# A change to a kernel

A Trainium2 kernel in raw Bass. Each change is traced through the code before it is run; then its result is given, and at the end why.

## The inputs

From the reference program:

~~~python
D_MODEL = 1024
BATCH = 1
SEQ = 1024
DEPTH = 1
DEC_BATCH = 1
DEC_SEQ = 32
PAST_LEN = 512
CHUNK = 64
N_META = 16
Q_BLOCK = 128
META_PAD = Q_BLOCK - N_META
RET_HEADS = 4
RET_QK_DIM = D_MODEL // 8
RET_V_DIM = D_MODEL // 4
RET_QK_W = RET_HEADS * RET_QK_DIM
RET_V_W = RET_HEADS * RET_V_DIM
FOX_HEADS = 8
FOX_DIM = D_MODEL // 8
FOX_W = FOX_HEADS * FOX_DIM
D_FF = 4 * D_MODEL
ROPE_BASE = 10000.0
EPS = 1e-6
NEG_INF = -1e30
IN_SIZES = (RET_QK_W, RET_QK_W, RET_V_W, RET_V_W, FOX_W, FOX_W, FOX_W, FOX_HEADS, D_MODEL, D_MODEL)
IN_W = 2 * RET_QK_W + 2 * RET_V_W + 3 * FOX_W + FOX_HEADS + 2 * D_MODEL
kernel_name = "hybrid_retention_fox_stream_step"
_drawn_inputs = setup_inputs
def setup_inputs(seed: int = 0) -> dict:
    key = jax.random.key(seed)
    ks = jax.random.split(key, 20)
    nrm = jax.random.normal
    x_prompt = nrm(ks[0], (BATCH, SEQ, D_MODEL), jnp.float32)
    x_sample = nrm(ks[1], (DEC_BATCH, DEC_SEQ, D_MODEL), jnp.float32)
    state_ret = 0.3 * nrm(ks[2], (DEPTH, DEC_BATCH, RET_HEADS, RET_QK_DIM, RET_V_DIM), jnp.float32)
    cache_fox_k = nrm(ks[3], (DEPTH, DEC_BATCH, PAST_LEN, FOX_HEADS, FOX_DIM), jnp.float32)
    cache_fox_v = nrm(ks[4], (DEPTH, DEC_BATCH, PAST_LEN, FOX_HEADS, FOX_DIM), jnp.float32)
    b_forget = jnp.linspace(1.0, 5.0, FOX_HEADS, dtype=jnp.float32)[None, :] + 0.1 * nrm(ks[5], (DEPTH, FOX_HEADS), jnp.float32)
    cache_fox_logf = jax.nn.log_sigmoid(
        b_forget[:, None, None, :] + 0.5 * nrm(ks[6], (DEPTH, DEC_BATCH, PAST_LEN, FOX_HEADS), jnp.float32))
    meta_tokens = nrm(ks[7], (N_META, D_MODEL), jnp.float32)
    norm1_g = 1.0 + 0.02 * nrm(ks[8], (DEPTH, D_MODEL), jnp.float32)
    w_in = nrm(ks[9], (DEPTH, D_MODEL, IN_W), jnp.float32) * D_MODEL ** -0.5
    q_norm_g = 1.0 + 0.02 * nrm(ks[10], (DEPTH, FOX_DIM), jnp.float32)
    k_norm_g = 1.0 + 0.02 * nrm(ks[11], (DEPTH, FOX_DIM), jnp.float32)
    ret_gn_g = 1.0 + 0.02 * nrm(ks[12], (DEPTH, RET_V_W), jnp.float32)
    w_ret_out = nrm(ks[13], (DEPTH, RET_V_W, D_MODEL), jnp.float32) * RET_V_W ** -0.5
    w_fox_out = nrm(ks[14], (DEPTH, FOX_W, D_MODEL), jnp.float32) * FOX_W ** -0.5
    w_o = nrm(ks[15], (DEPTH, D_MODEL, D_MODEL), jnp.float32) * D_MODEL ** -0.5
    norm2_g = 1.0 + 0.02 * nrm(ks[16], (DEPTH, D_MODEL), jnp.float32)
    w_ff1 = nrm(ks[17], (DEPTH, D_MODEL, D_FF), jnp.float32) * D_MODEL ** -0.5
    w_ff2 = nrm(ks[18], (DEPTH, D_FF, D_MODEL), jnp.float32) * D_FF ** -0.5
    return {"x_prompt": x_prompt, "x_sample": x_sample, "state_ret": state_ret,
            "cache_fox_k": cache_fox_k, "cache_fox_v": cache_fox_v, "cache_fox_logf": cache_fox_logf,
            "meta_tokens": meta_tokens, "norm1_g": norm1_g, "w_in": w_in, "b_forget": b_forget,
            "q_norm_g": q_norm_g, "k_norm_g": k_norm_g, "ret_gn_g": ret_gn_g,
            "w_ret_out": w_ret_out, "w_fox_out": w_fox_out, "w_o": w_o, "norm2_g": norm2_g,
            "w_ff1": w_ff1, "w_ff2": w_ff2}
def setup_inputs(seed=0):
    import zlib
    import numpy as np
    out = dict(_drawn_inputs(seed))
    spreads = {}
    factors = {'q_norm_g': 186.898, 'ret_gn_g': 22.17, 'norm2_g': 9.279}
    for name, (base, spread) in spreads.items():
        noise = np.random.default_rng([zlib.crc32(name.encode()), seed]).standard_normal(out[name].shape)
        drawn = base * np.exp(spread * noise) if base else spread * noise
        out[name] = __import__('jax').numpy.asarray(drawn.astype(out[name].dtype))
    for name, factor in factors.items():
        out[name] = (out[name] * factor).astype(out[name].dtype)
    return out
~~~

## The kernel

This version passes the check below. Parts that the changes do not touch are left out, as marked.

~~~python
from contextlib import ExitStack
import concourse.bass as bass
from concourse import mybir
F32 = mybir.dt.float32
F32R = mybir.dt.float32r
ALU = mybir.AluOpType
ACT = mybir.ActivationFunctionType
AX = mybir.AxisListType
P = 128
D = 1024
KC = D // P
SEQ = 1024
NT = SEQ // P
NS = 32
NM = 16
NPAST = 512
NC = NPAST // P
TOUT = SEQ + NS
TALL = TOUT + NM
TPAD = (NT + 1) * P
NQ = NT + 1
FH = 8
RH = 4
RV = 256
EPS = 1e-6
SCALE = float(P) ** -0.5
NEG = -1e30
W_RQ, W_RV, W_RG, W_FQ, W_FK, W_FV, W_FF, W_GA, W_GB = 0, 1024, 2048, 3072, 4096, 5120, 6144, 6152, 7176
UNIT = 1024
NB = 2
def hybrid_step(nc, x_prompt, x_sample, state_ret, cache_k, cache_v, cache_logf, meta, norm1_g, w_in,
# ... lines 32 to 35 left out
    def sb(name, shape, dt=F32, stack=ctx):
        return stack.enter_context(nc.sbuf_tensor(name, shape, dt))
    def sem(name):
        return ctx.enter_context(nc.semaphore(name))
    def wait(eng, s, value):
        if not isinstance(value, int) or value > 0:
            eng.wait_ge(s, value)
# ... lines 43 to 64 left out
    def dram(name, shape, dt=F32):
        return nc.dram_tensor(name, shape, dt, kind="Internal").ap()
# ... lines 67 to 86 left out
    stat = sb("stat", [P, 8, 18])
# ... lines 88 to 92 left out
    def arena(sizes):
        with ExitStack() as s:
            return [sb(n, shape, dt, s) for n, shape, dt in sizes]
    xt, xn, g1, xsq = arena([("x_rows", [P, NQ, D], F32), ("xn_rows", [P, 2, D], F32), ("norm1_bc", [P, D], F32), ("x_squares", [P, 2, D], F32)])
    lfc, cosT, sinT, rows, gq, gk, lf, cst, crow, lfr, nchl, junk = arena([
        ("lf_tmp", [FH, 2, TALL], F32), ("cos", [P, TALL], F32), ("sin", [P, TALL], F32),
        ("strip_rows", [P, 2, NQ, 256], F32), ("gq_bc", [P, P], F32), ("gk_bc", [P, P], F32), ("logf_T", [FH, TALL], F32),
        ("cumsum", [FH, TALL + NPAST], F32), ("cache_lf_rows", [P, NC, FH], F32),
        ("logf_rows", [P, NQ, FH], F32), ("negc_hl", [FH, 2, SEQ + NM + NPAST + NS], F32R), ("row_squares", [P, 18, P], F32)])
# ... lines 102 to 126 left out
    pd = ctx.enter_context(nc.psum_tensor("ps_dense", [P, NB, 512], F32))
    pt = ctx.enter_context(nc.psum_tensor("ps_turn", [P, 2, 512], F32))
    ps = ctx.enter_context(nc.psum_tensor("ps_scores", [P, 3 * 512], F32))
    po = ctx.enter_context(nc.psum_tensor("ps_out", [P, 512], F32))
# ... lines 131 to 134 left out
    bank_free = sem("dense_read")
# ... lines 136 to 141 left out
    a_root = sem("root_ready")
# ... lines 143 to 150 left out
        def __init__(self, first, step=0, i=None):
            self.first, self.step, self.i = first, step, i
        def __add__(self, k):
            return At(self.first + k, self.step, self.i)
        def __sub__(self, k):
            return self + (-k)
        def mod(self, m):
            assert self.i is None or self.step % m == 0
            return self.first % m
        def times(self, m, plus=0):
            return At(self.first * m + plus, self.step * m, self.i).v
        def over(self, m):
            assert self.i is None or self.step % m == 0
            return At(self.first // m, self.step // m, self.i)
        @property
        def v(self):
            return self.first if self.i is None else self.i * self.step + self.first
    STRIPS = 16
    U_STRIP, N_STRIP = 1, 3
    U_TURN, N_TURN = U_STRIP + 2 * STRIPS, N_STRIP + NQ * STRIPS
    U_GB, N_GB = U_TURN + 3 * FH, N_TURN + 9 * FH
    U_FOX, N_FOX = U_GB + 8, N_GB + 24
    U_RET, N_RET = U_FOX + 8, N_FOX + 24
    U_WO, N_WO = U_RET + 8, N_RET + 24
    U_MLP, N_MLP = U_WO + 8, N_WO + 4 * NQ
    G_N = 36
    U_END = U_MLP + 64
    A_NORM1 = 2 * NQ
    A_FOX, A_RET, A_M, A_NORM2 = A_NORM1 + 8, A_NORM1 + 16, A_NORM1 + 24, A_NORM1 + 24 + 2 * NQ
    ST_STRIP = 48
    ST_TURN = ST_STRIP * STRIPS
    ST_GB = ST_TURN + 64 * FH
    ST_RET = ST_GB + 16 * 8
    def ring(u):
        return 1 + (u.first - U_TURN) % 3 if U_TURN <= u.first < U_GB else u.mod(4)
    def load_unit(sp, u, src):
        wait(sp, w_lo_s, (u - 1).v)
        k = src.shape[1]
        sp.dma_start(raw[:, u.mod(2), :].rearrange("p (k m) -> p k m", k=k), src).then_inc(w_in_s[u.mod(2)], 16)
    def split_hi(act, u, n):
        act.wait_ge(w_in_s[u.mod(2)], At(u.first // 2, u.step // 2, u.i).times(16, 16))
        wait(act, mm_done, n.v)
        nc.scalar.copy(wh[:, ring(u), :], raw[:, u.mod(2), :]).then_inc(w_hi_s, 1)
    def split_lo(dve, u):
        dve.wait_ge(w_hi_s, (u + 1).v)
        nc.vector.tensor_tensor(wl[:, ring(u), :], raw[:, u.mod(2), :], wh[:, ring(u), :],
                                ALU.subtract).then_inc(w_lo_s, 1)
# ... lines 198 to 210 left out
    def turned_step(pe, n, us, c, w, **kw):
        turned_piece(pe, n, us, c, w, 0, parts=1, **kw)
    def strip_step(pe, n, u, i):
        wait(pe, bank_free, (n - 1).v)
        for k in range(KC):
            us = (u + k // 4).mod(4)
            a, b = (x[:, us, 256 * (k % 4):256 * (k % 4) + 256] for x in (wh, wl))
            t = slice(i * P, i * P + P)
            for q, (lhs, rhs) in enumerate(((xh, b), (xl, a), (xh, a))):
                mm = nc.tensor.matmul(pd[:, n.mod(NB), 0:256], lhs[:, k, t], rhs,
                                      start=(k == 0 and q == 0), stop=(k == KC - 1 and q == 2))
        mm.then_inc(mm_done, 1)
    def strip_src(w, c):
        return [w[:, 4 * j:4 * j + 4, c] for j in range(2)]
    def link(dve, ins, chain):
        ins.then_inc(dch, 1)
        chain[0] = chain[0] + 1
        dve.wait_ge(dch, chain[0].v)
    def root_start(dve, src, w, inv, chain):
        link(dve, nc.vector.tensor_scalar(stat[:, 1, 0:w], src, inv, EPS, ALU.mult, ALU.add), chain)
    def root_end(dve, w, scale, chain):
        v, r, rr, e, t, o = stat[:, 1, 0:w], stat[:, 2, 0:w], stat[:, 3, 0:w], stat[:, 4, 0:w], stat[:, 6, 0:w], stat[:, 5, 0:w]
        link(dve, nc.vector.reciprocal(rr, r), chain)
        link(dve, nc.vector.tensor_tensor(e, rr, rr, ALU.mult), chain)
        link(dve, nc.vector.tensor_tensor(t, e, v, ALU.mult), chain)
        link(dve, nc.vector.tensor_scalar(e, t, -0.5, 1.5, ALU.mult, ALU.add), chain)
        link(dve, nc.vector.scalar_tensor_tensor(o, rr, scale, e, ALU.mult, ALU.mult), chain)
    def turn_rows_pe(pe, rows_ap, i, a_base, norm_base):
        pe.wait_ge(v_norm, norm_base + i + 1)
        for g in range(2):
            wait(pe, a_lo, a_base + max(2 * i + g - 1, 0))
            for c in range(4):
                mm = nc.tensor.transpose(pt[:, g, c * P:c * P + P],
                                         rows_ap[:, i % 2, (4 * g + c) * P:(4 * g + c + 1) * P], ident[:])
            mm.then_inc(t_done[g], 1)
    def act_cols(x, i, g):
        return x[:, 4 * g:4 * g + 4, i * P:i * P + P]
    def turn_rows_act(act, i, t_base):
        for g in range(2):
            act.wait_ge(t_done[g], t_base[g] + i + 1)
            nc.scalar.copy(act_cols(xh, i, g), pt[:, g, :].rearrange("p (c t) -> p c t", c=4)).then_inc(a_hi, 1)
    def turn_rows_dve(dve, i, h_base, l_base=None):
        for g in range(2):
            dve.wait_ge(a_hi, h_base + 2 * i + g + 1)
            nc.vector.tensor_tensor(act_cols(xl, i, g), pt[:, g, :].rearrange("p (c t) -> p c t", c=4),
                                    act_cols(xh, i, g), ALU.subtract).then_inc(a_lo, 1)
    def att_groups():
        out = []
        for q in range(6):
            out.append((-1, q, len(out) % 2))
        for j in range(NT):
            blocks = list(range(j + 1)) + [NT]
            for b in range(0, len(blocks), 4):
                out.append((j, blocks[b:b + 4], len(out) % 2))
        out.append((NT, list(range(NC + 1)), len(out) % 2))
        return out
    GROUPS = att_groups()
    PER_BANK = [sum(g[2] == b for g in GROUPS) for b in range(2)]
    T_ATT = [NQ + 1, NQ + 1]
    T_NORM2 = [T_ATT[b] + FH * PER_BANK[b] for b in range(2)]
    T_FIN = [T_NORM2[b] + NQ for b in range(2)]
    def nth(g):
        return sum(x[2] == GROUPS[g][2] for x in GROUPS[:g])
    def step_groups(j):
        return [g for g in range(len(GROUPS)) if GROUPS[g][0] == j]
    NKEY = SEQ + NM
    def turn_prologue(q):
        if q < 2:
            return [(qrow[:, 4 * q + x, :], x * P, P) for x in range(4)], [(qT[:, 512 * q:512 * q + 512], 0, 512)]
        if q < 4:
            z = q - 2
            return ([(krow[:, 4 * z + x, :], x * P, P) for x in range(4)],
                    [(kT[:, NM + 512 * z:NM + 512 * z + 512], 0, 512)])
        if q == 4:
            return ([(kcrow[:, 0, :], 0, P), (qsrow[:], P, NS), (kmrow[:], P + 32, NM), (ksrow[:], P + 64, NS)],
                    [(kcT[:, 0:P], 0, P), (qT[:, SEQ:TOUT], P, NS), (kT[:, 0:NM], P + 32, NM),
                     (kT[:, NKEY:NKEY + NS], P + 64, NS)])
        return [(kcrow[:, x + 1, :], x * P, P) for x in range(3)], [(kcT[:, P:], 0, 3 * P)]
    def prob_block(j, b):
        if j == NT:
            return b * P, (P if b < NC else NS)
        return (0, NM) if b == NT else (NM + b * P, P)
# ... lines 293 to 313 left out
    ATT = FH * 9
    E0, O0 = 1, 1
    CH = [(TOUT, NM)] + [(i * P, P) for i in range(NT)] + [(SEQ, NS)]
    NCH = len(CH)
    D_GQ, D_COL = P, 2 * P
    C_KP, C_KM, C_KS, C_GP, C_GS = range(5)
    RT_GROUPS = [(e, [(e, 4 * z + x, P) for x in range(4)]) for e in range(2) for z in range(2)]
# ... lines 321 to 324 left out
    strip_ok = sem("strip_ready")
    ssq2 = sem("strip_ssq")
# ... lines 327 to 346 left out
    def _(sp):
# ... lines 348 to 358 left out
        def strip_units(u, c):
            for j in range(2):
                load_unit(sp, u + j, win[:, 4 * j:4 * j + 4, c])
# ... lines 362 to 371 left out
        for kind in range(1, 4):
# ... lines 373 to 375 left out
        def load_qk(h):
            hc = bass.ds(h.times(P), P)
            for dst, src in ((qrow[:], pq[NM:, hc].rearrange("(i p) d -> p i d", p=P)), (qsrow[:], sq[:, hc]),
                             (krow[:], pk[NM:, hc].rearrange("(i p) d -> p i d", p=P)), (kmrow[:], pk[0:NM, hc]),
                             (ksrow[:], sk[:, hc]), (kcrow[:], ck[:, hc].rearrange("(i p) d -> p i d", p=P))):
                sp.dma_start(dst, src).then_inc(ld_qk, 16)
        def load_v(h):
            hc = bass.ds(h.times(P), P)
            for dst, src in ((vrow[:], pv[NM:, hc].rearrange("(i p) d -> p i d", p=P)), (vmrow[:], pv[0:NM, hc]),
                             (vsrow[:], sv[:, hc]), (vcrow[:], cv[:, hc].rearrange("(i p) d -> p i d", p=P))):
                sp.dma_start(dst, src).then_inc(ld_v, 16)
            row = negc[:, bass.ds(h.v, 1), :].rearrange("a b n -> a (b n)")
            sp.dma_start(ncr[0:2, :].bitcast(F32), row.bitcast(F32)).then_inc(ld_n, 16)
        def turn_unit(h, q):
            load_unit(sp, At(U_TURN + 3 * h.first + q, 3 * h.step, h.i),
                      win[:, :, bass.ds(h.times(P, (W_RQ, W_RG, W_GA)[q]), P)])
# ... lines 392 to 400 left out
        def next_head(h):
            turn_unit(h + 1, 0)
            turn_unit(h + 1, 1)
            sp.wait_ge(s_done, h.times(9, 1))
            load_qk(h + 1)
            turn_unit(h + 1, 2)
            sp.wait_ge(o_done, h.times(9, 9))
            load_v(h + 1)
# ... lines 409 to 412 left out
        def branch_unit(x):
            w, q = ((win, x), (wfo, x - 8), (wro, x - 16))[x // 8]
            c = q * P + (W_GB if w is win else 0)
            load_unit(sp, At(U_GB + x), w[:, :, c:c + P])
        def load_gate(x, kind):
            sp.wait_ge(bank_free, N_FOX + 3 * (x - 1))
            sp.dma_start(stage[:, x % 2, 0:TOUT], gates[3 * (x % 8) + kind]).then_inc(g_in[x % 2], 16)
        def load_ret_qk(r):
            for dst, src in ((rqT[:], rot[r]), (rkT[:], rot[RH + r]), (dec[:], c_decay[r])):
                sp.dma_start(dst, src).then_inc(ld_r, 16)
        def load_ret_v(r):
            c = slice(r * RV, r * RV + RV)
            for dst, src in ((rvrow[:], prv[NM:, c].rearrange("(i p) d -> p i d", p=P)), (rvm[:], prv[0:NM, c]),
                             (rvs[:], srv[:, c])):
                sp.dma_start(dst, src).then_inc(ld_rv, 16)
        def load_ret_gate(r):
            for dst, src in ((s0s[:], st_in[r]), (rgT[:, 0, :], gates[6 * r]), (rgT[:, 1, :], gates[6 * r + 3])):
                sp.dma_start(dst, src).then_inc(ld_s, 16)
# ... lines 431 to 494 left out
        sp.wait_ge(h_st, 32)
        sp.wait_ge(bank_free, N_MLP + 8 * G_N)
        def hload(i):
            n = P if i < NT else NS
            sp.dma_start(hback[0:n, i % 2, :], hrow[i * P:i * P + n, :]).then_inc(hb_in[i % 2], 16)
# ... lines 500 to 513 left out
    def _(pool):
        nc.gpsimd.memset(xt[:, NT, :], 0.0).then_inc(pad_ok, 1)
        def store_strip(s, prompt, sample, c, normed, n=None):
            if normed:
                pool.wait_ge(strip_ok, (s + 1).v)
            else:
                pool.wait_ge(bank_free, (n + NQ).v)
            src = rows[:, s.mod(2)]
            pool.dma_start(prompt[NM:, c].rearrange("(i p) d -> p i d", p=P), src[:, 0:NT, :]).then_inc(stored, 16)
            pool.dma_start(sample[:, c], src[0:NS, NT, :]).then_inc(stored, 16)
            pool.dma_start(prompt[0:NM, c], src[NS:NS + NM, NT, :]).then_inc(stored, 16)
            pool.wait_ge(stored, s.times(ST_STRIP, ST_STRIP))
        def store_logf():
            pool.wait_ge(nc_ok, 1)
            pool.dma_start(negc.rearrange("a h n -> h a n").bitcast(F32), nchl[:].bitcast(F32)).then_inc(lf_st, 16)
            pool.wait_ge(lf_r, 1)
            pool.dma_start(plf[NM:, :].rearrange("(i p) h -> p i h", p=P), lfr[:, 0:NT, :]).then_inc(lf_st, 16)
            pool.dma_start(slf, lfr[0:NS, NT, :]).then_inc(lf_st, 16)
            pool.dma_start(plf[0:NM, :], lfr[NS:NS + NM, NT, :]).then_inc(lf_st, 16)
            pool.wait_ge(lf_st, 64)
# ... lines 534 to 536 left out
        for kind, (p_rows, s_rows) in ((1, (pk, sk)), (2, (pv, sv)), (3, (prv, srv))):
# ... lines 538 to 543 left out
        def row_of(x, h, m=1, k=0):
            return x[bass.ds(h.times(m, k), 1)].rearrange("a p n -> (a p) n")
        with pool.Fori(0, FH // 2) as i:
            for b in range(2):
# ... lines 548 to 550 left out
                pool.wait_ge(stored, h.times(64, ST_TURN + 16))
                pool.wait_ge(bank_free, h.times(9, N_TURN + 6))
                pool.dma_start(row_of(gates, h, 3, 0), stage[:, 1 - b, 0:TOUT]).then_inc(stored, 16)
                pool.wait_ge(stored, h.times(64, ST_TURN + 32))
                pool.wait_ge(o_read, h.times(9, O0 + 9))
                pool.dma_start(row_of(foxT, h), fst[:]).then_inc(stored, 16)
                pool.wait_ge(stored, h.times(64, ST_TURN + 48))
                pool.wait_ge(bank_free, h.times(9, N_TURN + 9))
                pool.dma_start(row_of(gates, h, 3, 1), stage[:, b, 0:TOUT]).then_inc(stored, 16)
                pool.wait_ge(stored, h.times(64, ST_TURN + 64))
        nc.gpsimd.memset(yraw[:, NT, :], 0.0)
        nc.gpsimd.memset(bns[:, NT, :], 1.0).then_inc(yz_ok, 1)
        def ret_head(r, gb):
            def store_gb(q):
                pool.wait_ge(bank_free, r.times(12, N_GB + 3 * q + 3))
                pool.dma_start(row_of(gates, r, 12, 3 * q + 2), stage[:, q % 2, 0:TOUT]).then_inc(stored, 16)
                pool.wait_ge(stored, r.times(64, ST_GB + 16 * q + 16))
# ... lines 568 to 586 left out
        nc.gpsimd.memset(hsb[:, NT, :], 0.0).then_inc(hz_ok, 1)
        pool.wait_ge(bank_free, N_MLP)
        pool.dma_start(hrow[0:SEQ, :].rearrange("(i p) d -> p i d", p=P), hsb[:, 0:NT, :]).then_inc(h_st, 16)
        pool.dma_start(hrow[SEQ:, :], hsb[0:NS, NT, :]).then_inc(h_st, 16)
        pool.wait_ge(h_st, 32)
    @block.tensor
    def _(pe):
# ... lines 594 to 598 left out
        for j, (c, w) in enumerate(T3):
            turned_step(pe, At(j), 0, c, w)
        def strip(u, n):
            pe.wait_ge(w_lo_s, (u + 2).v)
            for i in range(NQ):
                strip_step(pe, n + i, u, i)
        def logf_turns():
            pe.wait_ge(small_in, 96)
            for c in range(NC):
                mm = nc.tensor.transpose(pt[0:FH, 0, c * P:c * P + P], crow[:, c, :], ident[:])
            mm.then_inc(t_done[0], 1)
            pe.wait_ge(lf_ok, 1)
            for i in range(NQ):
                w = P if i < NT else NS + NM
                mm = nc.tensor.transpose(pt[0:w, 1, FH * i:FH * i + FH], lf[:, i * P:i * P + w], ident[0:FH, 0:FH])
            mm.then_inc(t_done[1], 1)
# ... lines 615 to 618 left out
        for kind in range(1, 4):
# ... lines 620 to 623 left out
        def tgroup(h, g):
            j, blocks, bank = GROUPS[g]
            pe.wait_ge(t_read[bank], h.times(PER_BANK[bank], T_READ0[bank] + nth(g)))
            if j < 0:
                for src, c, n in turn_prologue(blocks)[0]:
                    mm = nc.tensor.transpose(pt[:, bank, c:c + n], src, ident[0:n, 0:n])
            else:
                for x, b in enumerate(blocks):
                    c, k = prob_block(j, b)
                    m, o = (NS, P + (x - 1) * NS) if j == NT and x else (P, x * P)
                    mm = nc.tensor.transpose(pt[0:k, bank, o:o + m], prob[0:m, j % 2, c:c + k], ident[0:m, 0:m])
            mm.then_inc(t_done[bank], 1)
        def turned_before(h, g):
            for b in range(2):
                pe.wait_ge(t_read[b], h.times(PER_BANK[b], T_READ0[b] + sum(x[2] == b for x in GROUPS[:g])))
# ... lines 639 to 661 left out
        def turn_probs(h, j):
            pe.wait_ge(p_done, h.times(9, j + 1))
            for g in step_groups(j)[:2]:
                tgroup(h, g)
# ... lines 666 to 684 left out
        def piece(h, p):
            x, j = p // 9, p // 3 % 3
            c, w = (T3 if x == 0 else O3)[j]
            u = At(U_TURN + 3 * h.first + x, 3 * h.step, h.i)
            if p % 9 == 0:
                pe.wait_ge(w_lo_s, (u + 1).v)
            turned_piece(pe, At(N_TURN + 9 * h.first + p // 3, 9 * h.step, h.i), ring(u), c, w, p % 3)
# ... lines 692 to 711 left out
        def ret_a(r, c):
            c0, m = CH[c]
            if c:
                pe.wait_ge(r_ad, r.times(NCH, c))
                nc.tensor.matmul(ps[0:m, 0:m], rkT[:, c0:c0 + m], rqT[:, c0:c0 + m], start=True, stop=True)
            nc.tensor.transpose(pt[0:m, 0, 0:P], rkT[:, c0:c0 + m], ident[:]).then_inc(r_a, 1)
        def ret_b(r, c):
            c0, m = CH[c]
# ... lines 720 to 726 left out
            else:
                st = s0s if c == NCH - 1 else state
                nc.tensor.matmul(ps[0:m, 512:512 + RV], sTd[0:m, c % 2, 0:m], v, start=True, stop=False)
                nc.tensor.matmul(ps[0:m, 512:512 + RV], qg[:, c % 2, 0:m], st[:], start=False, stop=True).then_inc(r_b, 1)
        def ret_piece(r, p):
            x, (c, w) = p // 9, O3[p // 3 % 3]
            if p % 9 == 0:
                pe.wait_ge(w_lo_s, r.times(4, U_GB + x + 1))
            turned_piece(pe, At(N_GB + 12 * r.first + p // 3, 12 * r.step, r.i), (U_GB + x) % 4, c, w, p % 3)
# ... lines 736 to 778 left out
        with pe.Fori(0, 8) as g:
# ... lines 780 to 783 left out
            for q in range(4):
# ... lines 785 to 787 left out
                for m in range(2):
                    for j, (c, w) in enumerate(O3):
                        turned_step(pe, At(N_MLP + 12 + 6 * q + 3 * m + j, G_N, g), (U_MLP + q) % 4, c, w,
                                    hi=uh, lo=ul, kc=4, m0=m * P)
        pe.wait_ge(bank_free, N_MLP + 8 * G_N)
        for i in range(NQ):
            w = P if i < NT else NS
# ... lines 795 to 801 left out
    def _(act):
        for i in range(NQ):
            act.wait_ge(x_in[i], 16 if i < NT else 32)
            wait(act, a_ssq, i - 1)
            nc.scalar.activation(xsq[:, i % 2, :], xt[:, i, :], ACT.Square, accum_out=stat[:, 0, i:i + 1]).then_inc(a_ssq, 1)
        act.wait_ge(dch, CH_ROOT1)
        nc.scalar.activation(stat[:, 2, 0:NQ], stat[:, 1, 0:NQ], ACT.Sqrt).then_inc(a_root, 1)
        for i in range(NQ):
            turn_rows_act(act, i, (0, 0))
        split_hi(act, At(0), At(0))
        split_hi(act, At(1), At(0))
        split_hi(act, At(2), At(0))
        act.wait_ge(lf_raw, 1)
        nc.scalar.activation(lfc[:, 0, :], lfc[:, 1, :], ACT.Exp, scale=-1.0).then_inc(e_done, 1)
        act.wait_ge(e_done, 1)
        nc.scalar.activation(lfc[:, 1, :], lfc[:, 0, :], ACT.Ln, bias=1.0).then_inc(lf_e, 1)
        def logf_rows():
            act.wait_ge(t_done[1], NQ + 1)
            nc.scalar.copy(lfr[:, 0:NT, :], pt[:, 1, 0:NT * FH].rearrange("p (i h) -> p i h", h=FH)).then_inc(t_read[1], 1)
            nc.scalar.copy(lfr[0:NS + NM, NT, :], pt[0:NS + NM, 1, NT * FH:NQ * FH]).then_inc(lf_r, 1)
        def strip(s, u, n, squares):
            for j in range(2):
                split_hi(act, u + 2 + j, n)
            if squares:
                for i in range(NQ):
                    act.wait_ge(bank_free, (n + i + 1).v)
                    for e in range(2):
                        ins = nc.scalar.activation(junk[:, 2 * i + e, :], rows[:, s.mod(2), i, e * P:e * P + P], ACT.Square,
                                                   accum_out=stat[:, 0, 2 * i + e:2 * i + e + 1])
                ins.then_inc(ssq2, 1)
                act.wait_ge(ssq_v, (s + 1).v)
                nc.scalar.activation(stat[:, 2, :], stat[:, 1, :], ACT.Sqrt).then_inc(a_root, 1)
        for s in range(4):
            strip(At(s), At(U_STRIP + 2 * s), At(N_STRIP + NQ * s), True)
            if s == 0:
                logf_rows()
        for kind in range(1, 4):
            with act.Fori(0, 2) as i:
                for s in range(2):
                    strip(At(4 * kind + s, 2, i), At(U_STRIP + 8 * kind + 2 * s, 4, i),
                          At(N_STRIP + NQ * (4 * kind + s), 2 * NQ, i), kind == 1)
        def exps(h, j):
            act.wait_ge(m_done, h.times(9, j + 1))
            m, n = (P, NM + P * (j + 1)) if j < NT else (NS, NPAST + NS)
            nc.scalar.activation(prob[0:m, j % 2, 0:n], ps[0:m, 0:n], ACT.Exp, bias=mx[0:m, j % 2:j % 2 + 1],
                                 accum_out=lsum[0:m, j % 2:j % 2 + 1]).then_inc(e_done, 1)
        def reads(h, gs):
            for g in gs:
                if GROUPS[g][2] == 1:
                    act.wait_ge(t_done[1], h.times(PER_BANK[1], T_ATT[1] + nth(g) + 1))
                    read_group(lambda o, i_: nc.scalar.copy(o, i_), g).then_inc(t_read[1], 1)
        def turn_split(h, x):
            split_hi(act, At(U_TURN + 3 * h.first + x, 3 * h.step, h.i),
                     At(N_TURN + 9 * h.first + 3 * x - 6, 9 * h.step, h.i))
        with act.Fori(0, FH // 2) as i:
            for b in range(2):
                h = At(b, 2, i)
                turn_split(h, 2)
                reads(h, range(6))
                exps(h, 0)
                for j in range(1, 9):
                    exps(h, j)
                    if j in (2, 5):
                        turn_split(h, 3 if j == 2 else 4)
                    reads(h, step_groups(j - 1))
                reads(h, step_groups(8))
        def open_gate(x, i=None, step=0):
            act.wait_ge(g_in[x % 2], At(16 * (x // 2 + 1), 8 * step, i).v)
            nc.scalar.activation(stage[:, x % 2, 0:TOUT], stage[:, x % 2, 0:TOUT], ACT.Sigmoid).then_inc(g_ok, 1)
        def ret_head(r, fox):
            def split(x):
                split_hi(act, At(U_GB + 4 * r.first + x, 4, r.i), At(N_GB + 12 * r.first + 3 * x - 6, 12, r.i))
            if fox:
                open_gate(0, r.i, 4)
            split(2)
            if fox:
                open_gate(1, r.i, 4)
            act.wait_ge(ld_s, r.times(48, 48))
            nc.scalar.activation(rgT[:], rgT[:], ACT.Silu).then_inc(r_g, 1)
            split(3)
            if fox:
                open_gate(2, r.i, 4)
            split(4)
            act.wait_ge(r_v, r.times(1, 1))
            nc.scalar.activation(stat[:, 2, 0:NQ], stat[:, 1, 0:NQ], ACT.Sqrt).then_inc(a_root, 1)
            if fox:
                open_gate(3, r.i, 4)
# ... lines 889 to 909 left out
        for s in range(4):
            for j in range(2):
                split_hi(act, At(U_WO + 2 * s + 2 + j), At(N_WO + NQ * s))
        act.wait_ge(bank_free, N_MLP)
        for i in range(NQ):
            wait(act, a_ssq, NQ + i - 1)
            nc.scalar.activation(hsq[:, i % 2, :], hsb[:, i, :], ACT.Square, accum_out=stat[:, 0, i:i + 1]).then_inc(a_ssq, 1)
        act.wait_ge(r_v, RH + 1)
        nc.scalar.activation(stat[:, 2, 0:NQ], stat[:, 1, 0:NQ], ACT.Sqrt).then_inc(a_root, 1)
        for i in range(NQ):
            turn_rows_act(act, i, T_NORM2)
        def mlp_group(g, tail):
            for q in range(4):
                split_hi(act, At(U_MLP + q + 2, 8, g), At(N_MLP + 3 * q, G_N, g))
                for j, (c, w) in enumerate(O3):
                    n = At(N_MLP + 3 * q + j, G_N, g)
                    act.wait_ge(mm_done, (n + 1).v)
                    par = (3 * q + j) % 2
                    nc.scalar.activation(relu[:, par, 0:w], pd[:, n.mod(NB), 0:w], ACT.Relu).then_inc(u_relu, 1)
                    act.wait_ge(bank_free, (n + 1).v)
                    nc.scalar.copy(uh[:, q, c:c + w], usq[:, par, 0:w]).then_inc(u_hi, 1)
            for q in range(4):
# ... lines 932 to 937 left out
    def _(dve):
        ch = [At(0)]
# ... lines 940 to 946 left out
        assert ch[0].v == CH_ROOT1
        dve.wait_ge(a_root, 1)
        root_end(dve, NQ, 1.0, ch)
        def norm_row(i, src, dst, gain, t_base):
            if i >= 2:
                for g in range(2):
                    dve.wait_ge(t_done[g], t_base[g] + i - 1)
            nc.vector.scalar_tensor_tensor(dst[:, i % 2, :], src[:, i, :], stat[:, 5, i:i + 1], gain[:],
                                           ALU.mult, ALU.mult).then_inc(v_norm, 1)
# ... lines 956 to 963 left out
        for j, (c, w) in enumerate(T3):
            dve.wait_ge(mm_done, j + 1)
            ins = nc.vector.tensor_scalar(lf[:, c:c + w], pd[0:FH, j % NB, 0:w], bfT[:, 0:1], None, ALU.add)
            ins.then_inc(bank_free, 1)
        dve.wait_ge(bank_free, 3)
        nc.vector.scalar_tensor_tensor(lfc[:, 1, :], lf[:], -1.0, lf[:], ALU.mult, ALU.max).then_inc(lf_raw, 1)
        def logf_rest():
            dve.wait_ge(lf_e, 1)
            link(dve, nc.vector.memset(lfc[:, 0, :], 1.0), ch)
            nc.vector.scalar_tensor_tensor(lf[:], lf[:], 0.0, lfc[:, 1, :], ALU.min, ALU.subtract).then_inc(lf_ok, 1)
            dve.wait_ge(lf_ok, 1)
            one = lfc[:, 0, :]
            dve.wait_ge(t_done[0], NQ + 1)
            nc.vector.tensor_copy(cst[:, NKEY:NKEY + NPAST], pt[0:FH, 0, :]).then_inc(t_read[0], 1)
            dve.wait_ge(t_read[0], 1)
            nc.vector.tensor_tensor_scan(cst[:, 0:NM], one[:, 0:NM], lf[:, TOUT:TALL], 0.0, ALU.mult, ALU.add).then_inc(o_read, 1)
            dve.wait_ge(o_read, 1)
            link(dve, nc.vector.tensor_tensor_scan(cst[:, NM:NKEY], one[:, 0:SEQ], lf[:, 0:SEQ], cst[:, NM - 1:NM], ALU.mult, ALU.add), ch)
            link(dve, nc.vector.tensor_tensor_scan(cst[:, NKEY:NKEY + NPAST], one[:, 0:NPAST], cst[:, NKEY:NKEY + NPAST], 0.0, ALU.mult, ALU.add), ch)
            link(dve, nc.vector.tensor_tensor_scan(cst[:, NKEY + NPAST:], one[:, 0:NS], lf[:, SEQ:TOUT], cst[:, NKEY + NPAST - 1:NKEY + NPAST], ALU.mult, ALU.add), ch)
            link(dve, nc.vector.tensor_scalar(nchl[:, 0, :], cst[:], -1.0, None, ALU.mult), ch)
            nc.vector.scalar_tensor_tensor(nchl[:, 1, :], cst[:], -1.0, nchl[:, 0, :], ALU.mult, ALU.subtract).then_inc(nc_ok, 1)
        def strip(s, u, n, gain, scale):
            for j in range(2):
                split_lo(dve, u + 2 + j)
            for i in range(NQ):
                if i == 0:
                    wait(dve, stored, s.times(ST_STRIP, -ST_STRIP) if s.i is not None or s.first > 1 else 0)
                dve.wait_ge(mm_done, (n + i + 1).v)
                ins = nc.vector.tensor_copy(rows[:, s.mod(2), i, :], pd[:, (n + i).mod(NB), 0:256])
                ins.then_inc(bank_free, 1)
            if gain is None:
                return
            dve.wait_ge(ssq2, (s + 1).v)
            nc.vector.tensor_scalar(stat[:, 1, :], stat[:, 0, :], 1.0 / P, EPS, ALU.mult, ALU.add).then_inc(ssq_v, 1)
            dve.wait_ge(a_root, (s + 2).v)
            root_end(dve, 18, scale, ch)
            for i in range(NQ):
                for e in range(2):
                    x = rows[:, s.mod(2), i, e * P:e * P + P]
                    ins = nc.vector.scalar_tensor_tensor(x, x, stat[:, 5, 2 * i + e:2 * i + e + 1], gain[:], ALU.mult, ALU.mult)
            ins.then_inc(strip_ok, 1)
        for s in range(4):
            strip(At(s), At(U_STRIP + 2 * s), At(N_STRIP + NQ * s), gq, SCALE)
            if s == 0:
                logf_rest()
        for kind in range(1, 4):
            c0 = ch[0]
            per = 10 if kind == 1 else 0
            with dve.Fori(0, 2) as i:
                ch[0] = At(c0.first, per, i)
                for s in range(2):
                    strip(At(4 * kind + s, 2, i), At(U_STRIP + 8 * kind + 2 * s, 4, i),
                          At(N_STRIP + NQ * (4 * kind + s), 2 * NQ, i), gk if kind == 1 else None, 1.0)
                assert ch[0].first == c0.first + per
            ch[0] = At(c0.first + 2 * per)
        def maxes(h, j):
            dve.wait_ge(s_done, h.times(9, j + 1))
            m, n = (P, NM + P * (j + 1)) if j < NT else (NS, NPAST + NS)
            nc.vector.tensor_reduce(mx[0:m, j % 2:j % 2 + 1], ps[0:m, 0:n], AX.X, ALU.max, negate=True).then_inc(m_done, 1)
        def scale_probs(h, j):
            dve.wait_ge(e_done, h.times(9, E0 + j + 1))
            m, n = (P, NM + P * (j + 1)) if j < NT else (NS, NPAST + NS)
            link(dve, nc.vector.reciprocal(linv[0:m, j % 2:j % 2 + 1], lsum[0:m, j % 2:j % 2 + 1]), ch)
            nc.vector.tensor_scalar(prob[0:m, j % 2, 0:n], prob[0:m, j % 2, 0:n], linv[0:m, j % 2:j % 2 + 1], None,
                                    ALU.mult).then_inc(p_done, 1)
        def reads(h, gs):
            for g in gs:
                if GROUPS[g][2] == 0:
                    dve.wait_ge(t_done[0], h.times(PER_BANK[0], T_ATT[0] + nth(g) + 1))
                    read_group(lambda o, i_: nc.vector.tensor_copy(o, i_), g).then_inc(t_read[0], 1)
        def out_read(h, j):
            dve.wait_ge(o_done, h.times(9, j + 1))
            if j == 0:
                dve.wait_ge(stored, h.times(64, ST_TURN - 16))
            w = NS if j == NT else P
            nc.vector.tensor_copy(fst[:, j * P:j * P + w], po[:, 0:w]).then_inc(o_read, 1)
        def turn_split(h, x):
            split_lo(dve, At(U_TURN + 3 * h.first + x, 3 * h.step, h.i))
        def turn_read(h, t):
            x, j = t // 3, t % 3
            c, w = (T3 if x == 0 else O3)[j]
            n = At(N_TURN + 9 * h.first + t, 9 * h.step, h.i)
            slot = (h.first + x) % 2
            if j == 0:
                dve.wait_ge(stored, h.times(64, ST_TURN + (-32, 0, 16)[x]))
            dve.wait_ge(mm_done, (n + 1).v)
            z = pd[:, n.mod(NB), 0:w]
            if x:
                nc.vector.tensor_copy(stage[:, slot, c:c + w], z).then_inc(bank_free, 1)
                return
            tmp = rtmp[:, n.mod(2)]
            nc.vector.tensor_tensor(tmp[:, 0, 0:w], z, cosT[:, c:c + w], ALU.mult)
            nc.vector.tensor_tensor(tmp[0:64, 1, 0:w], z[64:P], sinT[64:P, c:c + w], ALU.mult)
            nc.vector.tensor_tensor(tmp[64:P, 1, 0:w], z[0:64], sinT[0:64, c:c + w], ALU.mult).then_inc(bank_free, 1)
            dve.wait_ge(bank_free, (n + 1).v)
            ins = nc.vector.tensor_tensor(stage[:, slot, c:c + w], tmp[:, 0, 0:w], tmp[:, 1, 0:w], ALU.add)
            if j == 2:
                ins.then_inc(unit_v, 1)
        dve.wait_ge(stored, ST_TURN)
        c0 = ch[0]
        with dve.Fori(0, FH // 2) as i:
            for b in range(2):
                h = At(b, 2, i)
                ch[0] = At(c0.first + 9 * b, 18, i)
                turn_split(h, 2)
                reads(h, range(3))
                turn_read(h, 0)
                reads(h, range(3, 6))
                turn_read(h, 1)
                maxes(h, 0)
                turn_read(h, 2)
                for j in range(1, 9):
                    scale_probs(h, j - 1)
                    maxes(h, j)
                    if j in (2, 5):
                        turn_split(h, 3 if j == 2 else 4)
                    if j in (2, 5, 8):
                        turn_read(h, {2: 3, 5: 5, 8: 7}[j])
                    reads(h, step_groups(j - 1))
                    if j in (3, 6):
                        turn_read(h, {3: 4, 6: 6}[j])
                    out_read(h, j - 1)
                scale_probs(h, 8)
                reads(h, step_groups(8))
                turn_read(h, 8)
                out_read(h, 8)
        ch[0] = At(c0.first + 9 * FH)
        def ret_ad(r, c):
            c0_, m = CH[c]
            dve.wait_ge(r_a, r.times(NCH, c + 1))
            if c >= 2:
                dve.wait_ge(r_b, r.times(NCH, c - 1))
            kcol = D_COL + (C_KM if c == 0 else (C_KS if c == NCH - 1 else C_KP))
            if c:
                nc.vector.tensor_tensor(sTd[0:m, c % 2, 0:m], ps[0:m, 0:m], dec[0:m, 0:m], ALU.mult)
                nc.vector.tensor_tensor(qg[:, c % 2, 0:m], rqT[:, c0_:c0_ + m], dec[:, D_GQ:D_GQ + m], ALU.mult)
            nc.vector.tensor_scalar(kd[0:m, c % 2, :], pt[0:m, 0, 0:P], dec[0:m, kcol:kcol + 1], None, ALU.mult).then_inc(r_ad, 1)
        def ret_bd(r, c):
            c0_, m = CH[c]
            dve.wait_ge(r_b, r.times(NCH, c + 1))
            U = ps[:, 1024:1024 + RV]
# ... lines 1106 to 1115 left out
        def gated(n, gate_count, slot, m, c, w, first):
            dve.wait_ge(g_ok, gate_count)
            dve.wait_ge(mm_done, (n + 1).v)
            z, gt = pd[:, n.mod(NB), 0:w], stage[:, slot, c:c + w]
            if first:
                nc.vector.tensor_tensor(m, z, gt, ALU.mult).then_inc(bank_free, 1)
                return
            nc.vector.tensor_tensor(mtmp[:, n.mod(2), 0:w], z, gt, ALU.mult).then_inc(bank_free, 1)
            dve.wait_ge(bank_free, (n + 1).v)
            nc.vector.tensor_tensor(m, m, mtmp[:, n.mod(2), 0:w], ALU.add).then_inc(m_ok, 1)
        c0 = ch[0]
        PER_R = 9 + 5
        def ret_head(r, fox):
            ch[0] = At(c0.first + PER_R * r.first, PER_R, r.i)
            def read(t):
                q, (c, w) = t // 3, O3[t % 3]
                n = At(N_GB + 12 * r.first + t, 12, r.i)
                if fox:
                    m = mT[:, bass.ds(r.times(4, q - 8), 1), c:c + w].rearrange("p a n -> p (a n)")
                    gated(n, r.times(4, q - 7), q % 2, m, c, w, True)
                    return
                if t % 3 == 0:
                    dve.wait_ge(stored, r.times(64, ST_GB + 16 * (q - 1)))
                dve.wait_ge(mm_done, (n + 1).v)
                nc.vector.tensor_copy(stage[:, q % 2, c:c + w], pd[:, n.mod(NB), 0:w]).then_inc(bank_free, 1)
            def split(x):
                split_lo(dve, At(U_GB + 4 * r.first + x, 4, r.i))
# ... lines 1143 to 1157 left out
            read(6)
            nc.vector.tensor_scalar(stat[:, 1, 0:NQ], bns[:, :, 7], 1.0, EPS, ALU.mult, ALU.add).then_inc(r_v, 1)
            split(4)
            dve.wait_ge(a_root, r.times(1, 10))
            root_end(dve, NQ, 1.0, ch)
            read(7)
            for i in range(NQ):
                m = P if i < NT else NS
                ins = nc.vector.tensor_scalar(yraw[0:m, i, :], yraw[0:m, i, :], bns[0:m, i, 6:7], stat[0:m, 5, i:i + 1],
                                              ALU.subtract, ALU.mult)
            ins.then_inc(r_n, 1)
            read(8)
            dve.wait_ge(r_g, r.times(1, 1))
            dve.wait_ge(ld_g, 16)
            for q, (e, tiles) in enumerate(RT_GROUPS):
# ... lines 1173 to 1178 left out
                else:
                    for ee in range(2):
                        ins = nc.vector.scalar_tensor_tensor(rgT[:, ee, SEQ:TOUT], pt[:, q % 2, P * ee:P * ee + NS],
                                                             gain(ee), rgT[:, ee, SEQ:TOUT], ALU.mult, ALU.mult)
                ins.then_inc(r_tr, 1)
                if q == 2:
                    read(9)
# ... lines 1186 to 1197 left out
        ch[0] = At(c0.first + PER_R * RH)
# ... lines 1199 to 1211 left out
        for s in range(4):
# ... lines 1213 to 1215 left out
            for i in range(NQ):
# ... lines 1217 to 1219 left out
                nc.vector.tensor_tensor(hsb[0:m, i, 256 * s:256 * s + 256], pd[0:m, n.mod(NB), 0:256],
                                        xrow[0:m, s % 2, i, :], ALU.add).then_inc(bank_free, 1)
        dve.wait_ge(a_ssq, 2 * NQ)
        nc.vector.tensor_scalar(stat[:, 1, 0:NQ], stat[:, 0, 0:NQ], 1.0 / D, EPS, ALU.mult, ALU.add).then_inc(r_v, 1)
        dve.wait_ge(a_root, 10 + RH)
        root_end(dve, NQ, 1.0, ch)
        dve.wait_ge(g2_in, 16)
# ... lines 1227 to 1233 left out
        def mlp_group(g, tail):
            for q in range(4):
                split_lo(dve, At(U_MLP + q + 2, 8, g))
                for j, (c, w) in enumerate(O3):
# ... lines 1238 to 1240 left out
                    nc.vector.scalar_tensor_tensor(usq[:, par, 0:w], pd[:, n.mod(NB), 0:w], 0.0, relu[:, par, 0:w],
                                                   ALU.max, ALU.mult).then_inc(bank_free, 1)
                    dve.wait_ge(u_hi, At(3 * q + j + 1, 12, g).v)
                    nc.vector.tensor_tensor(ul[:, q, c:c + w], usq[:, par, 0:w], uh[:, q, c:c + w], ALU.subtract).then_inc(u_lo, 1)
            for q in range(4):
                if q < 2 or not tail:
                    split_lo(dve, At(U_MLP + 6 + q, 8, g))
                for m in range(2):
                    for j, (c, w) in enumerate(O3):
                        n = At(N_MLP + 12 + 6 * q + 3 * m + j, G_N, g)
                        dve.wait_ge(mm_done, (n + 1).v)
                        dve.wait_ge(bank_free, n.v)
                        y = yT[:, 2 * q + m, c:c + w]
                        nc.vector.tensor_tensor(y, y, pd[:, n.mod(NB), 0:w], ALU.add).then_inc(bank_free, 1)
        with dve.Fori(0, 7) as g:
            mlp_group(g, False)
        mlp_group(7, True)
        for i in range(NQ):
# ... lines 1259 to 1262 left out
            for g in range(2):
                dve.wait_ge(t_done[g], T_FIN[g] + i + 1)
                nc.vector.tensor_tensor(yout[0:w, i % 2, 512 * g:512 * g + 512], pt[0:w, g, :],
                                        hback[0:w, i % 2, 512 * g:512 * g + 512], ALU.add).then_inc(y_rd, 1)
    ctx.close()
_INS = ["x_prompt", "x_sample", "state_ret", "cache_fox_k", "cache_fox_v", "cache_fox_logf", "meta_tokens",
        "norm1_g", "w_in", "b_forget", "q_norm_g", "k_norm_g", "ret_gn_g", "w_ret_out", "w_fox_out", "w_o",
        "norm2_g", "w_ff1", "w_ff2"]
_OUTS = [(1, 1024, 1024), (1, 32, 1024), (1, 1, 4, 128, 256), (1, 1, 1040, 8, 128), (1, 1, 1040, 8, 128),
# ... lines 1272 to 1298 left out
def kernel(**inputs):
# ... lines 1300 to 1305 left out
    for name, a in named:
        a = np.ascontiguousarray(a)
        arrays[f"in_{name}"] = a
        args.append(nc.dram_tensor(f"in_{name}", a.shape, mybir.dt.from_np(a.dtype), kind="ExternalInput").ap())
    for i, shape in enumerate(_OUTS):
        args.append(nc.dram_tensor(f"out_{i}", shape, F32, kind="ExternalOutput").ap())
# ... lines 1312 to 1315 left out
~~~

## The check

Each version is built for the chip and then run in the instruction-level simulator with its race detector on. The run must end, and the outputs must be finite and agree with the reference within bounds. A version can fail by a data race, a semaphore race, a deadlock, NaN or inf, wrong values, a read of memory that it has not written, or a refusal by the build. The simulator fills memory that was never written with NaN and refuses most reads of bytes that still belong to an earlier tile.

## Change 1, to the kernel above

~~~diff
--- before.py
+++ after.py
@@ -819,9 +819,13 @@
             act.wait_ge(t_done[1], NQ + 1)
             nc.scalar.copy(lfr[:, 0:NT, :], pt[:, 1, 0:NT * FH].rearrange("p (i h) -> p i h", h=FH)).then_inc(t_read[1], 1)
             nc.scalar.copy(lfr[0:NS + NM, NT, :], pt[0:NS + NM, 1, NT * FH:NQ * FH]).then_inc(lf_r, 1)
-        def strip(s, u, n, squares):
+        def strip(s, root, squares):
+            u, n = At(U_STRIP + 2 * s.first, 2 * s.step, s.i), At(N_STRIP + NQ * s.first, NQ * s.step, s.i)
             for j in range(2):
                 split_hi(act, u + 2 + j, n)
+            if root:
+                act.wait_ge(ssq_v, s.v)
+                nc.scalar.activation(stat[:, 2, :], stat[:, 1, :], ACT.Sqrt).then_inc(a_root, 1)
             if squares:
                 for i in range(NQ):
                     act.wait_ge(bank_free, (n + i + 1).v)
@@ -829,17 +833,17 @@
                         ins = nc.scalar.activation(junk[:, 2 * i + e, :], rows[:, s.mod(2), i, e * P:e * P + P], ACT.Square,
                                                    accum_out=stat[:, 0, 2 * i + e:2 * i + e + 1])
                 ins.then_inc(ssq2, 1)
-                act.wait_ge(ssq_v, (s + 1).v)
-                nc.scalar.activation(stat[:, 2, :], stat[:, 1, :], ACT.Sqrt).then_inc(a_root, 1)
-        for s in range(4):
-            strip(At(s), At(U_STRIP + 2 * s), At(N_STRIP + NQ * s), True)
-            if s == 0:
-                logf_rows()
-        for kind in range(1, 4):
-            with act.Fori(0, 2) as i:
-                for s in range(2):
-                    strip(At(4 * kind + s, 2, i), At(U_STRIP + 8 * kind + 2 * s, 4, i),
-                          At(N_STRIP + NQ * (4 * kind + s), 2 * NQ, i), kind == 1)
+        strip(At(0), False, True)
+        logf_rows()
+        with act.Fori(0, 3) as i:
+            for s in range(2):
+                strip(At(1 + s, 2, i), True, True)
+        strip(At(7), True, True)
+        strip(At(8), True, False)
+        strip(At(9), False, False)
+        with act.Fori(0, 3) as i:
+            for s in range(2):
+                strip(At(10 + s, 2, i), False, False)
         def exps(h, j):
             act.wait_ge(m_done, h.times(9, j + 1))
             m, n = (P, NM + P * (j + 1)) if j < NT else (NS, NPAST + NS)
@@ -856,14 +860,13 @@
         with act.Fori(0, FH // 2) as i:
             for b in range(2):
                 h = At(b, 2, i)
-                turn_split(h, 2)
                 reads(h, range(6))
                 exps(h, 0)
                 for j in range(1, 9):
                     exps(h, j)
-                    if j in (2, 5):
-                        turn_split(h, 3 if j == 2 else 4)
                     reads(h, step_groups(j - 1))
+                    if j in (1, 3, 5):
+                        turn_split(h, {1: 2, 3: 3, 5: 4}[j])
                 reads(h, step_groups(8))
         def open_gate(x, i=None, step=0):
             act.wait_ge(g_in[x % 2], At(16 * (x // 2 + 1), 8 * step, i).v)
@@ -983,40 +986,44 @@
             link(dve, nc.vector.tensor_tensor_scan(cst[:, NKEY + NPAST:], one[:, 0:NS], lf[:, SEQ:TOUT], cst[:, NKEY + NPAST - 1:NKEY + NPAST], ALU.mult, ALU.add), ch)
             link(dve, nc.vector.tensor_scalar(nchl[:, 0, :], cst[:], -1.0, None, ALU.mult), ch)
             nc.vector.scalar_tensor_tensor(nchl[:, 1, :], cst[:], -1.0, nchl[:, 0, :], ALU.mult, ALU.subtract).then_inc(nc_ok, 1)
-        def strip(s, u, n, gain, scale):
+        def strip(s, gain=None, scale=None):
+            u, n = At(U_STRIP + 2 * s.first, 2 * s.step, s.i), At(N_STRIP + NQ * s.first, NQ * s.step, s.i)
             for j in range(2):
                 split_lo(dve, u + 2 + j)
             for i in range(NQ):
                 if i == 0:
                     wait(dve, stored, s.times(ST_STRIP, -ST_STRIP) if s.i is not None or s.first > 1 else 0)
                 dve.wait_ge(mm_done, (n + i + 1).v)
-                ins = nc.vector.tensor_copy(rows[:, s.mod(2), i, :], pd[:, (n + i).mod(NB), 0:256])
-                ins.then_inc(bank_free, 1)
-            if gain is None:
-                return
-            dve.wait_ge(ssq2, (s + 1).v)
-            nc.vector.tensor_scalar(stat[:, 1, :], stat[:, 0, :], 1.0 / P, EPS, ALU.mult, ALU.add).then_inc(ssq_v, 1)
-            dve.wait_ge(a_root, (s + 2).v)
-            root_end(dve, 18, scale, ch)
-            for i in range(NQ):
-                for e in range(2):
-                    x = rows[:, s.mod(2), i, e * P:e * P + P]
-                    ins = nc.vector.scalar_tensor_tensor(x, x, stat[:, 5, 2 * i + e:2 * i + e + 1], gain[:], ALU.mult, ALU.mult)
-            ins.then_inc(strip_ok, 1)
-        for s in range(4):
-            strip(At(s), At(U_STRIP + 2 * s), At(N_STRIP + NQ * s), gq, SCALE)
-            if s == 0:
-                logf_rest()
-        for kind in range(1, 4):
+                nc.vector.tensor_copy(rows[:, s.mod(2), i, :], pd[:, (n + i).mod(NB), 0:256]).then_inc(bank_free, 1)
+                if gain is None:
+                    continue
+                if i == 0:
+                    dve.wait_ge(ssq2, s.v)
+                    nc.vector.tensor_scalar(stat[:, 1, :], stat[:, 0, :], 1.0 / P, EPS, ALU.mult, ALU.add).then_inc(ssq_v, 1)
+                if i == 1:
+                    dve.wait_ge(a_root, (s + 1).v)
+                    root_end(dve, 18, scale, ch)
+                if 1 <= i <= 3:
+                    for x in range(3 * i - 3, 3 * i):
+                        for e in range(2):
+                            r = rows[:, 1 - s.mod(2), x, e * P:e * P + P]
+                            ins = nc.vector.scalar_tensor_tensor(r, r, stat[:, 5, 2 * x + e:2 * x + e + 1], gain[:], ALU.mult, ALU.mult)
+                if i == 3:
+                    ins.then_inc(strip_ok, 1)
+        strip(At(0))
+        logf_rest()
+        for first, gain, scale in ((1, gq, SCALE), (5, gk, 1.0)):
             c0 = ch[0]
-            per = 10 if kind == 1 else 0
             with dve.Fori(0, 2) as i:
-                ch[0] = At(c0.first, per, i)
+                ch[0] = At(c0.first, 10, i)
                 for s in range(2):
-                    strip(At(4 * kind + s, 2, i), At(U_STRIP + 8 * kind + 2 * s, 4, i),
-                          At(N_STRIP + NQ * (4 * kind + s), 2 * NQ, i), gk if kind == 1 else None, 1.0)
-                assert ch[0].first == c0.first + per
-            ch[0] = At(c0.first + 2 * per)
+                    strip(At(first + s, 2, i), gain, scale)
+                assert ch[0].first == c0.first + 10
+            ch[0] = At(c0.first + 20)
+        strip(At(9))
+        with dve.Fori(0, 3) as i:
+            for s in range(2):
+                strip(At(10 + s, 2, i))
         def maxes(h, j):
             dve.wait_ge(s_done, h.times(9, j + 1))
             m, n = (P, NM + P * (j + 1)) if j < NT else (NS, NPAST + NS)
@@ -1066,24 +1073,22 @@
             for b in range(2):
                 h = At(b, 2, i)
                 ch[0] = At(c0.first + 9 * b, 18, i)
-                turn_split(h, 2)
                 reads(h, range(3))
                 turn_read(h, 0)
                 reads(h, range(3, 6))
+                maxes(h, 0)
                 turn_read(h, 1)
-                maxes(h, 0)
-                turn_read(h, 2)
                 for j in range(1, 9):
                     scale_probs(h, j - 1)
                     maxes(h, j)
-                    if j in (2, 5):
-                        turn_split(h, 3 if j == 2 else 4)
                     if j in (2, 5, 8):
                         turn_read(h, {2: 3, 5: 5, 8: 7}[j])
                     reads(h, step_groups(j - 1))
-                    if j in (3, 6):
-                        turn_read(h, {3: 4, 6: 6}[j])
+                    if j in (1, 3, 6):
+                        turn_read(h, {1: 2, 3: 4, 6: 6}[j])
                     out_read(h, j - 1)
+                    if j in (1, 3, 5):
+                        turn_split(h, {1: 2, 3: 3, 5: 4}[j])
                 scale_probs(h, 8)
                 reads(h, step_groups(8))
                 turn_read(h, 8)
~~~

### Trace

1. The hunks in order.
 - ACT `strip(s, root, squares)`: derives `u`, `n` from `s`. The Sqrt (stat[:,1] to stat[:,2], `ssq_v`, `a_root`) moves ahead of the squares and serves strip s-1.
 - ACT calls: 0; loop 1..6; 7; 8 (root only); 9; loop 10..15.
 - ACT heads: `turn_split` 2, 3, 4 move to after `reads` at j = 1, 3, 5.
 - DVE `strip`: copies of strip s into rows[s%2] interleave with statistics, `root_end` and gain of strip s-1 in rows[1-s%2]; `strip_ok` comes at i = 3.
 - DVE calls: 0; loops 1..4 with gq and 5..8 with gk; 9; loop 10..15.
 - DVE heads: `maxes(h, 0)` before `turn_read` 1, `turn_read` 2 at j = 1, splits after `out_read` at j = 1, 3, 5.

2. Strip counts. ACT covers 1 + 6 + 3 + 6 = 16 strips; DVE 1 + 4 + 4 + 1 + 6 = 16. For s = At(1,2,i), `u` = At(3,4,i) and `n` = At(12,18,i). The moduli 2 and 4 divide the steps, so `mod` does not assert. Trip i=1 gives s=3, u=7, n=30 = 3+27. In the final loop s=15 gives u=31, so its splits reach units 33 and 34. `ring` there uses first values below 33 and gives slots 1 and 2, which equal 1+(33-33)%3 and 1+(34-33)%3.

3. Handshake values. Strip 1: DVE waits `ssq2` >= 1 (ACT squares of strip 0), then raises `ssq_v` to 1. ACT waits `ssq_v` >= 1 and raises `a_root` to 2, since norm1 left 1; DVE waits `a_root` >= 2. Strip 4: values 4, 4, 5. Strip 8: 8, 8, 9. The first retention head then waits `r.times(1, 10)` = 10, which its own Sqrt supplies. `ssq2` gets 8 increments, from strips 0..7. These counts agree.

4. Can the two engines block each other? ACT in strip s waits `ssq_v` >= s, raised after DVE's copy i=0. That copy needs `mm_done` >= n+1 and therefore units split in strip s-1. DVE's preceding `ssq2` >= s needs strip s-1's copies. DVE's later `a_root` >= s+1 wait sits after copy 1, and ACT gives it before any square of strip s. No wait depends on its own successor.

5. Are stat rows overwritten while read? ACT squares of s write stat[:,0] only after `ssq_v` >= s, attached to the `tensor_scalar` that read it. DVE rewrites stat[:,1] in s+1 after having waited `a_root` >= s+1, so that Sqrt is finished. ACT rewrites stat[:,2] after `ssq_v` >= s+1, which follows the linked `reciprocal` of the earlier `root_end`. DVE reading its own stat[:,1] in `root_end` is behind `a_root`, which implies `ssq_v` was signalled on completion. stat[:,5] is linked before the gain instructions. The Trainium skill's VectorE page warns that a stale same-engine scalar read needs a semaphore; the final `link` supplies it.

6. rows hazards. Gain of strip s-1 reads copies made by DVE earlier. ACT's squares waited `bank_free` for all nine, and DVE waits `ssq2`, so the data is complete. ACT's current squares read rows[s%2], the other half. i = 1, 2, 3 cover tiles 0-2, 3-5, 6-8: eighteen instructions, the last raising `strip_ok`. DVE has a strict FIFO queue, and the store waits for that last completion.

7. Does the store circle wait close? DVE strip s, i=0, waits `stored` >= 48(s-1), i.e. strips 0..s-2. Strip s-2 was normalised inside strip s-1. Strip 8 waits 336, strips 0..6; the strip 7 store needs `strip_ok` >= 8, raised in strip 8 at i=3; strip 9 then waits 384. Strips 0..7 get exactly eight `strip_ok` increments. Strip 1 in a loop now waits for i*96+0, zero on the first trip, which is met immediately; rows[1] has no earlier strip there. The wait for strip 3 is 96, as required. Pool's kind-0 loop is left out, but its `store_strip` condition is printed.

8. Chain count. Formerly the sections added 4*5 + 5 (logf) + 20 = 45 links. Now 5 + 20 + 20 = 45, with 10 links per trip in each of the two gain loops. The assertion `ch[0].first == c0.first + 10` holds. Any later constant base is unchanged.

9. logf. ACT calls `logf_rows` after strip 0, and DVE calls `logf_rest` after its copies. lf_e is raised before ACT strip 0. PE's turns need `lf_ok` and `small_in`. ACT no longer waits for a root there, and DVE strip 1 depends on `ssq2` >= 1, raised before `logf_rows`. This closes.

10. Weight splits in a head. x=2 waits `mm_done` >= N_TURN+9h and writes ring slot 3, last used by the previous head's unit 2. x=3 waits +3, slot 1; x=4 waits +6, slot 2. Conditions are unchanged and now placed later. SP: `turn_unit(h+1,0)` needs x=1 split in the previous head; `turn_unit(h+1,1)` needs x=2, now j=1; `turn_unit(h+1,2)` needs x=3, j=3. Thus x=3 and x=4 have their raw data available without a cycle. `load_qk(h+1)` moves behind x=2 but is used only by the next head.

11. Could PE demand unit 2 too early? `piece` 18 begins dense group 6. `turned_piece` is partly left out; if its bank wait is that of `strip_step`, group 6 needs `bank_free` including group 4, read at j=3, after the j=1 split. The queue would already stall there in the old order.

12. Could delayed reads block PE? Under that same bank wait group 3 needs read 1, now behind `maxes(h, 0)`; group 4 needs read 2, now at j=1 behind `maxes(h, 1)`. A cycle would follow if PE put group 3 ahead of scores 0, or group 4 ahead of scores 1 or ahead of `turn_probs(h, 0)`. The PE order is left out. Reads 3 and 4 fall at j=2 and j=3, which suggests groups 3 and 4 come later. This remains the one opening.

13. stage and stores. Read 3 waits `stored` >= ST_TURN+64h, the previous head. Read 6 at j=6 waits +16, the rotated store released by `unit_v` from read 2 at j=1. Early `maxes(h, 0)` writes mx slot 0 after `scale_probs(h-1, 8)` waited for `e_done`. rtmp reuse stays on DVE with the `bank_free` wait before each sum.

14. Weighing: no printed line gives a fault. The riskiest new access is the gain pass in rows[1-s%2] beside ACT's squares, closed by `dve.wait_ge(ssq2, s.v)` with `a_root` >= s+1. The residual risk is a deadlock from the hidden PE piece placement in step 12. The forecast is a pass.

Verdict before the run: it passes the check (chance of passing: 88 in 100).

### Result

The version passed the check.

## Why change 1 passed

A near version deadlocked:

~~~text
DeadlockException: Deadlock detected!
simulate(): machine quiescent with 44 timeline(s) still parked — deadlock:
  core 0 I-1560: parked on SemWait { wait: SyncWait { sync_type: semaphore, id: 105, ant_name: Some("dense_read"), wait_mode: sem_ge_imm, wait_value: Some(13), wait_reg: None }, receive_overhead_ns: 29 }
  core 0 I-1577: parked on Devi
~~~

From that version to this one:

~~~diff
--- before.py
+++ after.py
@@ -820,7 +820,11 @@
             nc.scalar.copy(lfr[:, 0:NT, :], pt[:, 1, 0:NT * FH].rearrange("p (i h) -> p i h", h=FH)).then_inc(t_read[1], 1)
             nc.scalar.copy(lfr[0:NS + NM, NT, :], pt[0:NS + NM, 1, NT * FH:NQ * FH]).then_inc(lf_r, 1)
-        def strip(s, u, n, squares):
+        def strip(s, root, squares):
+            u, n = At(U_STRIP + 2 * s.first, 2 * s.step, s.i), At(N_STRIP + NQ * s.first, NQ * s.step, s.i)
             for j in range(2):
                 split_hi(act, u + 2 + j, n)
+            if root:
+                act.wait_ge(ssq_v, s.v)
+                nc.scalar.activation(stat[:, 2, :], stat[:, 1, :], ACT.Sqrt).then_inc(a_root, 1)
             if squares:
                 for i in range(NQ):
@@ -830,15 +834,15 @@
                                                    accum_out=stat[:, 0, 2 * i + e:2 * i + e + 1])
                 ins.then_inc(ssq2, 1)
-                act.wait_ge(ssq_v, (s + 1).v)
-                nc.scalar.activation(stat[:, 2, :], stat[:, 1, :], ACT.Sqrt).then_inc(a_root, 1)
-        for s in range(4):
-            strip(At(s), At(U_STRIP + 2 * s), At(N_STRIP + NQ * s), True)
-            if s == 0:
-                logf_rows()
-        for kind in range(1, 4):
-            with act.Fori(0, 2) as i:
-                for s in range(2):
-                    strip(At(4 * kind + s, 2, i), At(U_STRIP + 8 * kind + 2 * s, 4, i),
-                          At(N_STRIP + NQ * (4 * kind + s), 2 * NQ, i), kind == 1)
+        strip(At(0), False, True)
+        logf_rows()
+        with act.Fori(0, 3) as i:
+            for s in range(2):
+                strip(At(1 + s, 2, i), True, True)
+        strip(At(7), True, True)
+        strip(At(8), True, False)
+        strip(At(9), False, False)
+        with act.Fori(0, 3) as i:
+            for s in range(2):
+                strip(At(10 + s, 2, i), False, False)
         def exps(h, j):
             act.wait_ge(m_done, h.times(9, j + 1))
~~~

The fragile place is the order inside ACT's `strip`. DVE now raises `ssq_v` for strip s-1 only inside its strip s, at i = 0, after `split_lo(dve, u + 2 + j)`, which waits for ACT's `split_hi` of the same strip. ACT therefore has to issue strip s's splits before waiting on `ssq_v`. The passing code does: `split_hi(act, u + 2 + j, n)` comes first, then `act.wait_ge(ssq_v, s.v)`.

The near version kept `act.wait_ge(ssq_v, (s + 1).v)` at the end of ACT's strip. At strip 0 that waits for 1. DVE, in strip 1, waits `w_hi_s` >= 6 for unit 5, while ACT has split only units 0 to 4. Each waits for the other.

Strip 0 leaves `dense_read` at 3 + 9 = 12, and no copy of strip 1 follows. PE has units 3 and 4, runs n = 12 and 13, and parks at n = 14 on `wait(pe, bank_free, (n - 1).v)`, which is 13, the printed value. The message does not name the engine, so PE is likely. The deciding rule comes from the code: a wait must not precede, on its own queue, the work its increment needs. In the kernel before change 1, DVE raised `ssq_v` in the same strip.

On a chip. No chip run of this version is shown, and a pass in the simulator leaves that open.

The trace in hindsight. The forecast was right. Step 4 decided it, but only in part: it asks whether ACT and DVE block each other and places the squares and Sqrt correctly. It leaves out the edge that deadlocked the near version, DVE's `split_lo` of strip s needing ACT's `split_hi` of strip s, issued before the `ssq_v` wait. Step 14 names the gain pass as riskiest, which is not that place. The handshake, store and link counts in steps 2, 3, 7 and 8 recount correctly. Steps 11 and 12 rested on the left-out `turned_piece` and PE order; the pass settles that doubt for the simulator only.

To carry over. When one engine's signal is delayed into its next loop trip, list every wait ahead of that signal and check that the receiving engine issues the work they need before it waits for the signal.
